# A change to a kernel

A Trainium2 kernel in raw Bass. Each change is traced through the code before it is run; then its result is given, and at the end why.

## The inputs

From the reference program:

~~~python
D_MODEL = 1024
BATCH = 1
SEQ = 1024
DEPTH = 1
GRID_W = 64
CTX_LEN = 256
HEAD_DIM = 64
N_HEADS_A = 8
N_KV_A = 2
GQA_GROUP = N_HEADS_A // N_KV_A
N_HEADS_B = 8
WIDTH_A = N_HEADS_A * HEAD_DIM
WIDTH_KV_A = N_KV_A * HEAD_DIM
WIDTH_B = N_HEADS_B * HEAD_DIM
MIX_WIDTH = WIDTH_A + WIDTH_B
IN_WIDTH = WIDTH_A + 2 * WIDTH_KV_A + 3 * WIDTH_B
WINDOW = 128
BLOCK_A = 128
NA_ROWS = 8
NA_COLS = 16
NA_Q_COLS = 16
NA_K_COLS = 32
N_EXPERTS = 32
TOP_K = 4
D_FF_EXPERT = D_MODEL
SWIGLU_LIMIT = 7.0
SWIGLU_ALPHA = 1.702
MOE_BLOCK = 128
ROPE_BASE = 10000.0
EPS = 1e-6
NEG_INF = -1e30
kernel_name = 'hybrid_window_natten_moe_dit_block'
_drawn_inputs = setup_inputs
def setup_inputs(seed: int = 0) -> dict:
    key = jax.random.key(seed)
    ks = jax.random.split(key, 22)
    f32 = jnp.float32
    def nrm(k, shape, s):
        return jax.random.normal(k, shape, f32) * s
    def gain(k, shape):
        return 1.0 + 0.05 * jax.random.normal(k, shape, f32)
    return {
        'x': nrm(ks[0], (BATCH, SEQ, D_MODEL), 1.0),
        'c': nrm(ks[1], (BATCH, D_MODEL), 1.0),
        'ctx': nrm(ks[2], (BATCH, CTX_LEN, D_MODEL), 1.0),
        'c_ctx': nrm(ks[3], (D_MODEL,), 1.0),
        'w_ada': nrm(ks[4], (DEPTH, D_MODEL, 6 * D_MODEL), 0.5 * D_MODEL ** -0.5),
        'b_ada': nrm(ks[5], (DEPTH, 6 * D_MODEL), 0.01),
        'g_pre_mix': gain(ks[6], (DEPTH, D_MODEL)),
        'g_post_mix': gain(ks[7], (DEPTH, D_MODEL)),
        'g_pre_ffn': gain(ks[8], (DEPTH, D_MODEL)),
        'g_post_ffn': gain(ks[9], (DEPTH, D_MODEL)),
        'w_in': nrm(ks[10], (DEPTH, D_MODEL, IN_WIDTH), D_MODEL ** -0.5),
        'g_grp_a': gain(ks[11], (DEPTH, WIDTH_A)),
        'g_grp_b': gain(ks[12], (DEPTH, WIDTH_B)),
        'sink_a': nrm(ks[13], (DEPTH, N_HEADS_A), 0.5),
        'rpb_b': nrm(ks[14], (DEPTH, N_HEADS_B, 2 * NA_ROWS - 1, 2 * NA_COLS - 1), 0.2),
        'w_out': nrm(ks[15], (DEPTH, MIX_WIDTH, D_MODEL), MIX_WIDTH ** -0.5),
        'w_router': nrm(ks[16], (DEPTH, D_MODEL, N_EXPERTS), D_MODEL ** -0.5),
        'b_router': nrm(ks[17], (DEPTH, N_EXPERTS), 0.01),
        'w_mlp1': nrm(ks[18], (DEPTH, N_EXPERTS, D_MODEL, 2 * D_FF_EXPERT), D_MODEL ** -0.5),
        'b_mlp1': nrm(ks[19], (DEPTH, N_EXPERTS, 2 * D_FF_EXPERT), 0.01),
        'w_mlp2': nrm(ks[20], (DEPTH, N_EXPERTS, D_FF_EXPERT, D_MODEL), D_FF_EXPERT ** -0.5),
        'b_mlp2': nrm(ks[21], (DEPTH, N_EXPERTS, D_MODEL), 0.01),
    }
def setup_inputs(seed=0):
    import zlib
    import numpy as np
    out = dict(_drawn_inputs(seed))
    spreads = {}
    factors = {'g_post_ffn': 3.78,
     'sink_a': 8.0,
     'rpb_b': 2.883,
     'b_router': 3.642,
     'b_mlp1': 8.0,
     'b_mlp2': 8.0}
    for name, (base, spread) in spreads.items():
        noise = np.random.default_rng([zlib.crc32(name.encode()), seed]).standard_normal(out[name].shape)
        drawn = base * np.exp(spread * noise) if base else spread * noise
        out[name] = __import__('jax').numpy.asarray(drawn.astype(out[name].dtype))
    for name, factor in factors.items():
        out[name] = (out[name] * factor).astype(out[name].dtype)
    return out
~~~

## The kernel

This version passes the check below. Parts that the changes do not touch are left out, as marked.

~~~python
import concourse.bass as bass
from concourse import mybir
from contextlib import ExitStack
import numpy as np
F32 = mybir.dt.float32
F32R = mybir.dt.float32r
BF16 = mybir.dt.bfloat16
I32 = mybir.dt.int32
U32 = mybir.dt.uint32
ALU = mybir.AluOpType
ACT = mybir.ActivationFunctionType
AX = mybir.AxisListType
P = 128
D = 1024
KD = D // P
SEQ, CTX = 1024, 256
T = SEQ // P
TC = CTX // P
HD = 64
# ... lines 20 to 25 left out
E, TOPK, FF = 32, 4, 1024
# ... lines 27 to 30 left out
UNIT = 512
# ... lines 32 to 38 left out
HALF = P // 2
PAIR_ROWS = P + HALF
PAIR_STEPS, SINGLE_STEPS = E + 1, 56
PAIR_SLOTS, SINGLE_SLOTS = PAIR_ROWS * PAIR_STEPS, P * SINGLE_STEPS
SLOTS = PAIR_SLOTS + SINGLE_SLOTS
PAIR_AT, SINGLE_AT, PAIR_COUNT, SINGLE_COUNT, TRIPLE_COUNT = 0, P, 2 * P, 2 * P + 1, 2 * P + 2
MIN_PAIRS = 2
CHUNKS = SLOTS // HALF
PAIR_CHUNKS = PAIR_SLOTS // HALF
GROUPS = TOPK * T
# ... lines 49 to 54 left out
THIRDS = ROW_HIGH + GROUPS
IOTA = THIRDS + E
# ... lines 57 to 60 left out
ROUTE_COLS = TRI + 2 * P
# ... lines 62 to 66 left out
def constants():
# ... lines 68 to 108 left out
    table = np.zeros((P, ROUTE_COLS), f)
# ... lines 110 to 128 left out
class Kernel:
    def __init__(self, nc, io):
        self.nc, self.io = nc, io
    def build(self):
        nc, io = self.nc, self.io
        with ExitStack() as ctx:
            self.semaphores = ctx.enter_context(ExitStack())
            self.psum = ctx.enter_context(nc.psum_tensor("psum", [P, 8, 512], F32))
            self.ident = ctx.enter_context(nc.sbuf_tensor("ident", [P, P], F32))
# ... lines 138 to 140 left out
            words = TOPK * T * E // 2
# ... lines 142 to 144 left out
            self.table = ctx.enter_context(nc.sbuf_tensor("step_table", [1, 2 * P + 3], I32))
# ... lines 146 to 154 left out
            with ExitStack() as until_middle:
                self.ring = until_middle.enter_context(nc.sbuf_tensor("ring", [P, 2, KD, UNIT], F32))
                with ExitStack() as until_attention:
                    qkv = lambda name, shape, dt=F32: until_attention.enter_context(nc.sbuf_tensor(name, shape, dt))
# ... lines 159 to 166 left out
            self.bias2 = ctx.enter_context(nc.sbuf_tensor("bias2", [E, D], F32))
            self.weights = ctx.enter_context(nc.sbuf_tensor("weights", [P, T, TOPK], F32))
            self.by_expert = ctx.enter_context(nc.sbuf_tensor("by_expert", [P, T, E], F32))
            self.dve_own = self.semaphores.enter_context(nc.semaphore("dve_own_late"))
            self.wring = ctx.enter_context(nc.sbuf_tensor("wring", [P, RING, KD, UNIT], F32))
# ... lines 172 to 177 stand in the diff
def scope(K, ctx):
    nc = K.nc
    sb = lambda name, shape, dt=F32: ctx.enter_context(nc.sbuf_tensor(name, shape, dt))
    sem = lambda name: K.semaphores.enter_context(nc.semaphore(name))
# ... lines 182 to 184 left out
    def link(ins):
        n[0] += 1
        ins.then_inc(sem, 1)
        engine.wait_ge(sem, base + n[0])
    link.count = n
    return link
def front(K):
    nc, io, ps, ring = K.nc, K.io, K.psum, K.ring
# ... lines 193 to 195 left out
    with ctx:
        sb, sem = scope(K, ctx)
# ... lines 198 to 257 left out
        LOW, HIGH = slice(HD, P), slice(0, HD)
# ... lines 259 to 267 left out
        def _(sp):
            sp.dma_start(crow[0:8, :], io["c"][0].rearrange("(k p) -> k p", p=P)).then_inc(c_loaded, 16)
            sp.dma_start(crow[8:16, :], io["c_ctx"].rearrange("(k p) -> k p", p=P)).then_inc(c_loaded, 16)
            sp.dma_start(K.ident[:, :], io["k_ident"]).then_inc(c_loaded, 16)
# ... lines 272 to 311 left out
        def _(pool):
# ... lines 313 to 324 left out
            pool.dma_start(K.skew_d.rearrange("q n k -> q (n k)"), io["k_zeros"].to_broadcast([GRID_W, BROWS * BW])).then_inc(skew_zeroed, 16)
# ... lines 326 to 331 left out
        def _(act):
# ... lines 333 to 335 left out
            def mean(t):
# ... lines 337 to 341 left out
                act.activation(stat[:, t, 1:2], stat[:, t, 0:1], ACT.Sqrt, bias=K.eps[:, :], scale=1.0 / D).then_inc(rms_done, 1)
# ... lines 343 to 355 left out
            for g, (u, kind, j, col, part, width) in enumerate(groups):
# ... lines 357 to 361 left out
                if kind in ("qa", "ka") and part < 2:
                    if rope >= 2:
                        act.wait_ge(rope_done, rope - 1)
                    act.activation(raw[:, rope % 2, :], ps[:, bank, :], ACT.Copy, scale=HD ** -0.5 if kind == "qa" else 1.0).then_inc(group_copied, 1)
# ... lines 366 to 378 left out
                act.activation(dst, ps[:, bank, 0:width], ACT.Copy, scale=HD ** -0.5 if kind == "qb" else 1.0).then_inc(group_copied, 1)
        @block.vector
        def _(dve):
            link = linker(dve, dve_own)
            dve.wait_ge(sig_done, 1)
            dve.tensor_tensor(csilu, crow, csig, ALU.mult).then_inc(silu_done, 1)
# ... lines 385 to 387 left out
            def ada(u):
                dve.wait_ge(ada_done, u + 1)
                row = modrow[0:2, u * UNIT:(u + 1) * UNIT]
                dve.tensor_tensor(row, ps[0:2, u % 2, :], row, ALU.add).then_inc(mod_done, 1)
            def scale(t):
                dve.wait_ge(rms_done, t + 1)
                link(dve.reciprocal(stat[:, t, 2:3], stat[:, t, 1:2]))
                dve.tensor_scalar(xin(t), xin(t), stat[:, t, 2:3], None, ALU.mult).then_inc(x_scaled, 1)
# ... lines 396 to 563 left out
def attention(K):
    nc, io, ps, ring = K.nc, K.io, K.psum, K.ring
    w_out = io["w_out"][0].rearrange("(k p) n -> p k n", p=P)
    ctx = ExitStack()
    with ctx:
        sb, sem = scope(K, ctx)
# ... lines 570 to 583 left out
        bias_loaded = [sem("bias_loaded0"), sem("bias_loaded1")]
# ... lines 585 to 601 left out
        def _(sp):
# ... lines 603 to 609 left out
            def load_bias(i, part, first):
                sp.wait_ge(bias_free, 2 * i + part + 1)
                for half in range(2):
                    src = K.bias_d.rearrange("q n k -> q (n k)")
                    src = bass.AP(tensor=src.tensor, offset=(first[half] + RPB_R * HEADS * part) * GRID_W, ap=[[BROWS * GRID_W, GRID_W], [RPB_R * GRID_W, HEADS], [1, LB]])
                    sp.dma_start(bias[GRID_W * half:GRID_W * (half + 1), HEADS * part:HEADS * part + HEADS, :], src).then_inc(bias_loaded[part], 16)
# ... lines 616 to 624 left out
            first = first_rows(0)
# ... lines 626 to 628 left out
            with sp.Fori(0, T - 1) as i:
                first = first_rows(i + 1)
# ... lines 631 to 644 left out
        def _(pool):
            pool.memset(zeros[:, :], 0.0).then_inc(zeros_set, 1)
            pool.dma_start(sink[:, :], io["sink_a"].to_broadcast([P, NHA])).then_inc(sink_loaded, 16)
            pool.sem_inc(bias_ready, 2)
            with pool.Fori(0, T) as i:
                pool.wait_ge(mask_b_loaded, 16 * i + 16)
                for part in range(2):
                    pool.wait_ge(bias_loaded[part], 32 * i + 32)
                    rows = bias[:, HEADS * part:HEADS * part + HEADS, :]
                    pool.tensor_tensor(rows, rows, mask_b[:, :].rearrange("p (a n) -> p a n", a=1).to_broadcast([P, HEADS, LB]), ALU.add).then_inc(bias_ready, 1)
# ... lines 655 to 657 left out
        def _(pe):
# ... lines 659 to 679 left out
            with pe.Fori(0, T) as i:
# ... lines 681 to 690 left out
                def values(s):
# ... lines 692 to 700 left out
                    for c in range(chunks):
                        row = (start >> 7) + c if c < local else None
# ... lines 703 to 719 left out
        def _(act):
# ... lines 721 to 723 left out
            def query(first, n, start):
                part, to, heads, source = q_piece(first, n)
                act.activation(qh[to, heads, :], source[part, :, bass.ds(start, P)], ACT.Copy).then_inc(q_high, 1)
# ... lines 727 to 733 left out
            with act.Fori(0, T) as i:
                next_start = act.value_load(tiles[0:1, bass.ds(i * TCOLS + (2 * TCOLS - 1), 1)], min_val=0, max_val=SEQ - P)
                def evacuate(s):
                    act.wait_ge(pt_done, i * NH + s + 1)
                    act.wait_ge(pv_done, i * NH + s + 1)
                    act.activation(PT[:, s % 2, 0:512], ps[:, 4, :], ACT.Copy).then_inc(pt_low, 1)
# ... lines 740 to 756 left out
        def _(dve):
# ... lines 758 to 768 left out
            def mask(s, at, link):
# ... lines 770 to 772 left out
                if s < NHA:
                    link(dve.tensor_tensor_reduce(S[:, s % 2, 0:keys(s)], flat[:, 128:768], mask_a[:, :], 1.0, sink[:, s:s + 1], ALU.add, ALU.max, mx[:, s, 0:1]))
                    dve.tensor_scalar(negm[:, s:s + 1], mx[:, s, 0:1], -1.0, None, ALU.mult).then_inc(s_masked, 1)
                else:
                    dve.tensor_tensor_reduce(S[:, s % 2, 0:LB], flat[:, 0:LB], bias[:, s - NHA, :], 1.0, NEG, ALU.add, ALU.max, mx[:, s, 0:1])
                    link(dve.tensor_tensor_reduce(S[:, s % 2, LB:LB + CTX], flat[:, LB:LB + CTX], zeros[:, :], 1.0, NEG, ALU.add, ALU.max, mx[:, s, 1:2]))
                    dve.tensor_scalar(negm[:, s:s + 1], mx[:, s, 0:1], mx[:, s, 1:2], -1.0, ALU.max, ALU.mult).then_inc(s_masked, 1)
# ... lines 780 to 788 left out
            with dve.Fori(0, T) as i:
# ... lines 790 to 795 left out
                def output(g):
# ... lines 797 to 806 left out
                    dve.tensor_tensor(o[:, g, :].rearrange("p (h d) -> p h d", h=NHA), ps[:, 6 + g, :].rearrange("p (h d) -> p h d", h=NHA), r, ALU.mult).then_inc(o_scaled, 1)
# ... lines 808 to 833 left out
def middle(K):
    nc, io, ps, ring = K.nc, K.io, K.psum, K.ring
    ctx = ExitStack()
    with ctx:
        sb, sem = scope(K, ctx)
        mix, xin = sb("mix", [P, 2, D]), sb("xres", [P, 2, D])
        mix_hi, mix_lo = sb("mix_hi", [P, 2, KD, P], F32R), sb("mix_lo", [P, 2, KD, P], F32R)
        out_hi, out_lo = sb("out_hi", [P, 2, KD, UNIT], F32R), sb("out_lo", [P, 2, KD, UNIT], F32R)
        h2T, h2T2 = sb("h2T", [P, KD, P]), sb("h2T2", [P, KD, P])
# ... lines 843 to 854 stand in the diff
        gate1, scale2, shift2, gain = sb("gate1", [P, D]), sb("scale2", [P, D]), sb("shift2", [P, D]), sb("gain", [P, 2, D])
        w_router, b_router = sb("w_router", [P, KD, E]), sb("b_router", [P, E])
        stat = sb("stat3", [P, T, 6])
        grp = sb("group_stat", [P, T, 3, 2])
        route = sb("route", [P, ROUTE_COLS])
# ... lines 860 to 862 left out
        chosen, before = sb("chosen", [P, T, E], BF16), sb("before", [P, T + 1, E], BF16)
# ... lines 864 to 867 left out
        at, at_rows = sb("at", [P, 6, E]), sb("at_rows", [P, 2, E])
# ... lines 869 to 871 left out
        slotf, sloti, split_i, split_f = sb("slotf", [P, GROUPS]), sb("sloti", [P, GROUPS], I32), sb("split_i", [P, 2, GROUPS], I32), sb("split_f", [P, 2, GROUPS])
        same = sb("same", [P, GROUPS, HALF], BF16)
        passed, ended = sb("passed", [P, 3, E]), sb("ended", [P, 3])
# ... lines 875 to 881 stand in the diff
        mix_loaded = [sem("mix_loaded0"), sem("mix_loaded1")]
        xr_loaded = [sem("xr_loaded0"), sem("xr_loaded1")]
        stored = [sem("stored0"), sem("stored1")]
        mt_done, mt_copied, proj_done, x1_done, h2_done, h2_shifted = (sem(n) for n in ("mt_done", "mt_copied", "proj_done", "x1_done", "h2_done", "h2_shifted"))
# ... lines 886 to 896 stand in the diff
        TABS = 3
        h2ts = [h2T, h2T2]
        w_high, w_low, mt_high, braw_loaded = sem("w_high"), sem("w_low"), sem("mt_high"), sem("braw_loaded")
        block = ctx.enter_context(nc.Block())
# ... lines 901 to 915 left out
        def _(pool):
            for dst, src in ((gate1, K.mod_d[0:1, 2 * D:3 * D]), (shift2, K.mod_d[0:1, 3 * D:4 * D]), (scale2, K.mod_d[0:1, 4 * D:5 * D])):
                pool.dma_start(dst[:, :], src.to_broadcast([P, D])).then_inc(rows_loaded, 16)
            pool.dma_start(gain[:, 0, :], io["g_post_mix"].to_broadcast([P, D])).then_inc(rows_loaded, 16)
            pool.dma_start(gain[:, 1, :], io["g_pre_ffn"].to_broadcast([P, D])).then_inc(rows_loaded, 16)
            pool.dma_start(w_router[:, :, :], io["w_router"][0].rearrange("(k p) n -> p k n", p=P)).then_inc(tabs_loaded, 16)
            pool.dma_start(b_router[:, :], io["b_router"].to_broadcast([P, E])).then_inc(tabs_loaded, 16)
            pool.dma_start(route[:, :], io["k_route"]).then_inc(tabs_loaded, 16)
            pool.wait_ge(w_low, 2 * KD)
            for part in range(3):
                rows = slice(E * part, E * part + E)
                pool.dma_start(braw[rows, :], io["b_mlp1"][0]).then_inc(braw_loaded, 16)
# ... lines 928 to 934 stand in the diff
            pool.wait_ge(tabs_loaded, 16 * TABS)
            for s in range(2):
                pool.wait_ge(stored[s], 32 * (T // 2))
        @block.tensor
        def _(pe):
            def to_columns(t):
# ... lines 941 to 945 left out
                for k in range(KD):
                    last = pe.transpose(ps[:, k // 4, (k % 4) * P:(k % 4 + 1) * P], mix[:, t % 2, k * P:(k + 1) * P], K.ident[:, :])
# ... lines 948 to 961 left out
            def route(t):
                pe.wait_ge(h2_shifted, t + 1)
# ... lines 964 to 977 left out
            for t in range(T):
# ... lines 979 to 982 left out
                route(t)
            pe.wait_ge(found, CHOSEN)
# ... lines 985 to 988 left out
            pe.matmul(ps[:, 7, 0:T * E], ones, flat(before[:, 0:T, :]), start=False, stop=True).then_inc(located, 1)
            pe.wait_ge(found, SPREAD)
            pe.matmul(ps[:, 6, 0:6 * E], triones[0:E, 1, :], spread[:, :, :].rearrange("p a n -> p (a n)"), start=True, stop=True).then_inc(located, 1)
            def locate(g):
# ... lines 993 to 1011 stand in the diff
            link = linker(act, act_own)
            def copy_h2(t):
# ... lines 1014 to 1016 left out
                act.activation(h2ts[t % 2][:, :, :].rearrange("p k n -> p (k n)"), ps[:, 0:2, :].rearrange("p b n -> p (b n)"), ACT.Copy).then_inc(h2t_copied, 1)
            def group_root(t):
# ... lines 1019 to 1021 left out
                act.activation(grp[:, t, 1, :], grp[:, t, 0, :], ACT.Sqrt, bias=K.eps[:, :], scale=1.0 / GROUP).then_inc(group_rms, 1)
            def weights_high(n):
                for k in range(KD):
                    act.activation(out_hi[:, n, k, :], ring[:, n, k, :], ACT.Copy, scale=K.colv[:, 40 + k:41 + k]).then_inc(w_high, 1)
            def mix_high(t):
# ... lines 1027 to 1029 left out
                act.activation(mix_hi[:, t % 2, :, :].rearrange("p k n -> p (k n)"), ps[:, 0:2, :].rearrange("p b n -> p (b n)"), ACT.Copy).then_inc(mt_high, 1)
# ... lines 1031 to 1035 left out
            for t in range(T):
# ... lines 1037 to 1043 left out
                act.activation(stat[:, t, 1:2], stat[:, t, 0:1], ACT.Sqrt, bias=K.eps[:, :], scale=1.0 / D).then_inc(rms1_done, 1)
# ... lines 1045 to 1048 left out
                act.activation(stat[:, t, 4:5], stat[:, t, 3:4], ACT.Sqrt, bias=K.eps[:, :], scale=1.0 / D).then_inc(rms2_done, 1)
            copy_h2(T - 1)
            act.wait_ge(found, SLOTTED)
            for g in range(ON_ACT):
                last = act.activation(apart[:, g, :], route[:, IOTA:IOTA + CHUNKS], ACT.Abs, scale=-1.0, bias=split_f[:, 0, ON_VECTOR + g:ON_VECTOR + g + 1])
            link(last)
# ... lines 1055 to 1063 stand in the diff
            def scale_mix(t):
                dve.wait_ge(group_rms, t + 1)
                link(dve.reciprocal(grp[:, t, 2, :], grp[:, t, 1, :]))
                for g in range(2):
                    rows = mix[:, t % 2, g * GROUP:(g + 1) * GROUP]
                    last = dve.tensor_scalar(rows, rows, grp[:, t, 2, g:g + 1], None, ALU.mult)
# ... lines 1070 to 1075 left out
            def weights_low(n):
                for k in range(KD):
                    dve.wait_ge(w_high, KD * n + k + 1)
                    dve.scalar_tensor_tensor(out_lo[:, n, k, :], ring[:, n, k, :], K.colv[:, 40 + k:41 + k], out_hi[:, n, k, :].bitcast(F32), ALU.mult, ALU.subtract).then_inc(w_low, 1)
# ... lines 1080 to 1087 left out
            row = lambda x: x.rearrange("p (a n) -> p a n", a=1)
# ... lines 1089 to 1101 left out
            def split_bias(part):
                rows = slice(E * part, E * part + E)
# ... lines 1104 to 1110 left out
                dve.tensor_copy(btab[rows, :], bpart[rows, :]).then_inc(btab_done, 1)
                if part < 2:
                    link(dve.tensor_tensor(brest[:, :], src[part][:, :], bpart[:, :], ALU.subtract))
# ... lines 1114 to 1120 stand in the diff
                    copy_mix(t + 1)
                if t + 2 < T:
                    scale_mix(t + 2)
# ... lines 1124 to 1129 left out
                link(dve.scalar_tensor_tensor(x1[:, s, :], ps[:, 2 + 2 * s:4 + 2 * s, :].rearrange("p b n -> p (b n)"), stat[:, t, 2:3], gate1[:, :], ALU.mult, ALU.mult))
                dve.wait_ge(xr_loaded[s], 16 * (t // 2 + 1))
                dve.tensor_tensor(x1[:, s, :], x1[:, s, :], xin[:, s, :], ALU.add).then_inc(x1_done, 1)
# ... lines 1133 to 1138 stand in the diff
                    split_bias(t - 2)
            choose(T - 1).then_inc(found, 1)
            dve.wait_ge(located, RANKED)
            link(dve.tensor_copy(count[:, :], ps[0:E, 7, T * E:T * E + 1]))
            link(dve.tensor_scalar(above[:, 0, :], route[0:E, ABOVE:ABOVE + HALVES], count[:, :], None, ALU.is_lt))
            link(dve.tensor_tensor(parts[:, :, :], above[:, :, :].to_broadcast([E, 3, HALVES]), route[0:E, STEPS:STEPS + 3 * HALVES].rearrange("p (a n) -> p a n", a=3), ALU.mult))
            link(dve.tensor_reduce(steps[:, :], parts[:, :, :], AX.X, ALU.add))
            for kind in range(3):
                last = dve.tensor_scalar(spread[:, kind, :], route[0:E, UPTO:UPTO + 2 * E], steps[:, kind:kind + 1], None, ALU.mult)
            last.then_inc(found, 1)
            dve.wait_ge(located, STARTED)
            link(dve.tensor_tensor(fits[:, :], route[:, THIRDS:THIRDS + E], ps[:, 6, 3 * E - 1:3 * E].to_broadcast([P, E]), ALU.is_le))
# ... lines 1151 to 1167 left out
            link(dve.tensor_tensor(shifted[:, :, :], shifted[:, :, :], wide(jump[:, :]), ALU.mult))
            link(dve.tensor_tensor(base[:, :, :], rank, wide(at_rows[:, 1, :]), ALU.add))
            link(dve.tensor_tensor(base[:, :, :], base[:, :, :], shifted[:, :, :], ALU.add))
            every = base[:, :, :].rearrange("p (a t) e -> p a (t e)", a=1).to_broadcast([P, TOPK, T * E])
            link(dve.tensor_tensor(prod[:, :, :, :].rearrange("p k t e -> p k (t e)"), K.pick[:, :, :, :].rearrange("p k t e -> p k (t e)"), every, ALU.mult))
# ... lines 1173 to 1175 left out
            link(dve.tensor_scalar(split_i[:, 1, :], sloti[:, :], HALF - 1, None, ALU.bitwise_and))
            dve.tensor_copy(split_f[:, :, :], split_i[:, :, :]).then_inc(found, 1)
            dve.wait_ge(found, SLOTTED)
            group = lambda x, n: x.rearrange("p (g a) -> p g a", a=1).to_broadcast([P, x.shape[1], n])
# ... lines 1180 to 1188 stand in the diff
            link(dve.tensor_reduce(ended[:, :], passed[:, :, :], AX.X, ALU.add))
            link(dve.scalar_tensor_tensor(ended[:, 1:2], ended[:, 1:2], later[:, :], ended[:, 2:3], ALU.add, ALU.add))
            dve.tensor_scalar(column[:, 0:2], ended[:, 0:2], float(E - 1), None, ALU.min).then_inc(found, 1)
            link(dve.tensor_scalar(pairs[:, 0:1], at[0:1, 0, E - 1:E], float(MIN_PAIRS), None, ALU.max))
            dve.tensor_tensor(rest[:, 0:1], at[0:1, 2, E - 1:E], pairs[:, 0:1], ALU.subtract)
            link(dve.tensor_tensor(triples[:, 0:1], pairs[:, 0:1], halves[0:1, :], ALU.min))
            link(dve.tensor_scalar(pairs[:, 1:2], pairs[:, 0:1], -1.0, None, ALU.add))
            link(dve.scalar_tensor_tensor(rest[:, 1:2], rest[:, 0:1], -2.0, pairs[:, 1:2], ALU.add, ALU.min))
            link(dve.tensor_tensor(triples[:, 1:2], triples[:, 0:1], rest[:, 1:2], ALU.min))
# ... lines 1198 to 1209 stand in the diff
SINGLE, PAIR, TRIPLE = 1, 2, 3
class Step:
# ... lines 1212 to 1228 left out
def experts(K):
    nc, io, ps = K.nc, K.io, K.psum
    w1 = io["w_mlp1"][0].rearrange("e (k p) n -> e p k n", p=P)
    w2 = io["w_mlp2"][0].rearrange("e (k p) n -> e p k n", p=P)
    CH = 2
# ... lines 1234 to 1238 left out
    with ctx:
        sb = lambda name, shape, dt=F32: ctx.enter_context(nc.sbuf_tensor(f"{name}_x", shape, dt))
        sem = lambda name: K.semaphores.enter_context(nc.semaphore(f"{name}_x"))
# ... lines 1242 to 1255 left out
        bias_loaded = sem("bias_loaded")
        w_loaded = [[sem(f"w_loaded{r}_{c}") for c in range(CH)] for r in range(RING)]
# ... lines 1258 to 1298 left out
        def wait_loaded(engine, st, u, c):
            engine.wait_ge(w_loaded[u % RING][c], 16 * ((NU // RING) * st.passes + u // RING + 1))
# ... lines 1301 to 1315 left out
        def _(sp):
# ... lines 1317 to 1329 left out
            first = Step(SINGLE, 0, 0, 0)
# ... lines 1331 to 1350 left out
            sp.dma_start(K.gate2[:, :], K.mod_d[0:1, 5 * D:6 * D].to_broadcast([P, D])).then_inc(K.late_loaded, 16)
            sp.dma_start(K.gain2[:, :], io["g_post_ffn"].to_broadcast([P, D])).then_inc(K.late_loaded, 16)
        @block.gpsimd
        def _(pool):
            counts = step_counts(pool)
            def slots(table, st):
                if st.kind == SINGLE:
                    at = nc.s_assert_within(st.s + counts[0], 1, SINGLE_STEPS - 1, skip_runtime_bounds_check_because="the singles and shorts of all experts are fewer than SINGLE_STEPS")
                    return table[:, bass.ds(2 * at + PAIR_CHUNKS, 1)]
                return table[:, bass.ds(3 * st.p, 2 * RMAX)].rearrange("p (r two) -> p r two", two=2)[:, :, 0]
# ... lines 1361 to 1364 left out
            first = Step(SINGLE, 0, 0, 0)
            pool.tensor_copy(token[:, 0:1], slots(K.token_of, first)).then_inc(gate_open, 1)
            pool.wait_ge(gate_open, 1)
            gather(first)
# ... lines 1369 to 1375 stand in the diff
            def body(st, kind):
                ahead = 2 if kind else 0
# ... lines 1378 to 1394 left out
                gate()
                for r in range(st.R):
                    rows = rows_in(st, r)
# ... lines 1398 to 1404 stand in the diff
            def piece(u, c):
                k = slice(KC * c, KC * (c + 1))
                act.activation(w_hi[:, u % HI, k, :], ring[:, u % RING, k, :], ACT.Copy).then_inc(hi_done, 1)
            def rows(st, r):
                act.wait_ge(xt_done, st.blocks + r + 1)
                here = ps[:, 6:8, :].rearrange("p b (k n) -> p (b k) n", n=P)
                if r == 0:
                    act.activation(x_hi[:, :, :].rearrange("p k n -> p (k n)"), ps[:, 6:8, :].rearrange("p b n -> p (b n)"), ACT.Copy).then_inc(xhi_done, 1)
                elif st.kind == PAIR:
                    act.activation(x_both[:, :, 0, 0:HALF], here[:, :, 0:HALF], ACT.Copy).then_inc(xhi_done, 1)
                else:
                    act.activation(x_both[:, :, :, 0:HALF], here.rearrange("p k (a n) -> p k a n", a=2), ACT.Copy).then_inc(xhi_done, 1)
            def other_part(st, n, r, bank):
# ... lines 1418 to 1421 left out
                if r == 1:
                    act.activation(low_part[0:HALF, slot, :], ps[HALF:P, bank, :], ACT.Copy).then_inc(low_copied, 1)
                else:
                    act.activation(low_part[HALF:P, slot, :], ps[0:HALF, bank, :], ACT.Copy).then_inc(low_copied, 1)
            def gate(st, j):
# ... lines 1427 to 1434 left out
                act.activation(sig[rows, j % 2, :], gates.rearrange("p (j two) -> p j two", two=2)[:, :, 0], ACT.Silu, scale=ALPHA).then_inc(sig_done, 1)
            def columns(st, j):
# ... lines 1437 to 1439 left out
                if r == 0:
                    act.activation(a_hi[:, 2 * n:2 * n + 2, :].rearrange("p k n -> p (k n)"), here, ACT.Copy, scale=1.0 / ALPHA).then_inc(ahi_done, 1)
                elif st.kind == PAIR:
                    act.activation(a_both[:, 2 * n:2 * n + 2, 0, 0:HALF], here.rearrange("p (k n) -> p k n", n=P)[:, :, 0:HALF], ACT.Copy, scale=1.0 / ALPHA).then_inc(ahi_done, 1)
                else:
                    act.activation(a_both[:, 2 * n:2 * n + 2, :, 0:HALF], here.rearrange("p (k a n) -> p k a n", a=2, n=HALF), ACT.Copy, scale=1.0 / ALPHA).then_inc(ahi_done, 1)
            def output(st, n):
# ... lines 1447 to 1450 left out
                act.activation(y[:, 0, h * UNIT:(h + 1) * UNIT], ps[:, down_bank(st, h, 0), :], ACT.Copy).then_inc(y_copied, 1)
            def ahead(st, nxt, u, c):
                at = (st, u) if u < st.units else (nxt, u - st.units)
                if at[0]:
                    wait_loaded(act, *at, c)
                    piece(at[1], c)
            def bank_of(st, n, r):
                return up_bank(st, n, r) if n < UP else down_bank(st, n - UP, r)
# ... lines 1459 to 1469 stand in the diff
                        gate(st, n - 1)
                    if n > UP:
# ... lines 1472 to 1528 left out
        def _(dve):
            counts = step_counts(dve)
            dve.sem_inc(lo_done, RING * CH)
# ... lines 1532 to 1534 left out
            dve.memset(xg[HALF:P, 1, :], 0.0).then_inc(unused_set, 1)
            dve.memset(sel_up[:, 1:3, HALF:P], 0.0).then_inc(sel_set, 1)
            link = linker(dve, K.dve_own)
            dve.tensor_tensor(expd[:, :, :], K.top[:, :, 0:TOPK], K.top[:, :, 0:1].to_broadcast([P, T, TOPK]), ALU.subtract).then_inc(weighed, 1)
# ... lines 1539 to 1547 left out
            def piece(st, u, c):
                k = slice(KC * c, KC * (c + 1))
                dve.wait_ge(hi_done, CH * (NU * st.passes + u) + c + 1)
                dve.tensor_tensor(w_lo[:, u % LO, k, :], ring[:, u % RING, k, :], w_hi[:, u % HI, k, :].bitcast(F32), ALU.subtract).then_inc(lo_done, 1)
            def rows(st, r):
# ... lines 1553 to 1557 left out
                elif st.kind == PAIR:
                    dve.tensor_tensor(x_both[:, :, 0, HALF:P], here[:, :, 0:HALF], x_both[:, :, 0, 0:HALF].bitcast(F32), ALU.subtract).then_inc(x_ready, 1)
                else:
                    dve.tensor_tensor(x_both[:, :, :, HALF:P], here.rearrange("p k (a n) -> p k a n", a=2), x_both[:, :, :, 0:HALF].bitcast(F32), ALU.subtract).then_inc(x_ready, 1)
# ... lines 1562 to 1571 left out
            def half_gate(st, n):
# ... lines 1573 to 1581 left out
                dve.scalar_tensor_tensor(act_o[rows, s, :], sig[rows, s, :], GATE_LIMIT, lin[rows, s, :], ALU.min, ALU.mult).then_inc(act_done, 1)
# ... lines 1583 to 1594 left out
            def gate(st, j):
# ... lines 1596 to 1603 left out
                dve.scalar_tensor_tensor(act_o[:, s, :], sig[:, s, :], GATE_LIMIT, lin[:, s, :], ALU.min, ALU.mult).then_inc(act_done, 1)
            def columns(st, j):
# ... lines 1606 to 1609 left out
                if r == 0:
                    dve.scalar_tensor_tensor(a_lo[:, k, :].rearrange("p k n -> p (k n)"), here, 1.0 / ALPHA,
                                             a_hi[:, k, :].bitcast(F32).rearrange("p k n -> p (k n)"), ALU.mult, ALU.subtract).then_inc(a_ready, 1)
                elif st.kind == PAIR:
                    dve.scalar_tensor_tensor(a_both[:, k, 0, HALF:P], here.rearrange("p (k n) -> p k n", n=P)[:, :, 0:HALF], 1.0 / ALPHA,
                                             a_both[:, k, 0, 0:HALF].bitcast(F32), ALU.mult, ALU.subtract).then_inc(a_ready, 1)
                else:
                    dve.scalar_tensor_tensor(a_both[:, k, :, HALF:P], here.rearrange("p (k a n) -> p k a n", a=2, n=HALF), 1.0 / ALPHA,
                                             a_both[:, k, :, 0:HALF].bitcast(F32), ALU.mult, ALU.subtract).then_inc(a_ready, 1)
            def select(st, chosen):
                for which, e in enumerate(chosen[1:] if st.kind == TRIPLE else ()):
                    dve.tensor_copy(sel_up[:, 2 + which, 0:HALF], onehot[:, bass.ds(e, 1)].to_broadcast([96, HALF]))
                col = onehot[:, bass.ds(chosen[0], 1)]
                if st.R == 2:
                    dve.tensor_copy(sel_up[:, 1, 0:HALF], col.to_broadcast([96, HALF]))
                dve.tensor_copy(sel_up[:, 0, :], col.to_broadcast([96, P])).then_inc(sel_up_ready, 1)
            def ahead(st, nxt, u, c):
                at = (st, u) if u < st.units else (nxt, u - st.units)
                if at[0]:
# ... lines 1629 to 1639 stand in the diff
                    if 1 <= n <= UP:
                        gate(st, n - 1)
                    if nxt or n + 1 < NU:
# ... lines 1643 to 1704 left out
        def _(pe):
# ... lines 1706 to 1721 left out
            def product(st, n, r, bank, hi, lo, both, nxt):
# ... lines 1723 to 1728 left out
                for c in range(CH):
# ... lines 1730 to 1733 left out
                    if r != 1:
                        pe.wait_ge(lo_done, CH * (NU * st.passes + u) + c + 1 + RING * CH)
# ... lines 1736 to 1750 left out
            first = Step(SINGLE, 0, 0, 0)
# ... lines 1752 to 1781 left out
def combine(K):
    nc, io = K.nc, K.io
    ctx = ExitStack()
    with ctx:
        sb, sem = scope(K, ctx)
# ... lines 1787 to 1797 left out
        ps = K.psum
        row_loaded = [[sem(f"row_loaded5_{s}_{k}") for k in range(TOPK)] for s in range(2)]
# ... lines 1800 to 1805 left out
        def _(sp):
            for t in range(T):
                for k in LATER:
                    if t >= 2:
                        sp.wait_ge(row_summed, (TOPK - ON_PE) * (t - 2) + k - ON_PE + 1)
# ... lines 1811 to 1842 left out
        def _(act):
            link = linker(act, act_own)
            def diagonals(t):
                if t >= 2:
                    act.wait_ge(row_summed, (TOPK - ON_PE) * (t - 1))
# ... lines 1848 to 1853 left out
            act.activation(byT[:, :, :].rearrange("p t n -> p (t n)"), ps[0:E, 0:2, :].rearrange("p b n -> p (b n)"), ACT.Copy).then_inc(by_copied, 1)
            for t in range(T):
# ... lines 1856 to 1859 left out
                act.activation(stat[:, t, 1:2], stat[:, t, 0:1], ACT.Sqrt, bias=K.eps[:, :], scale=1.0 / D).then_inc(rms_done, 1)
        @block.vector
        def _(dve):
            link = linker(dve, K.dve_own, K.dve_owned)
            def add(t):
                s = t % 2
                dve.wait_ge(row_summed, (TOPK - ON_PE) * (t + 1))
                for k in range(ON_PE):
                    dve.wait_ge(row_loaded[s][k], 16 * (t // 2 + 1))
                    sofar = acc[:, s, :] if k else ps[:, 2 + 2 * (t % 3):4 + 2 * (t % 3), :].rearrange("p b n -> p (b n)")
                    dve.scalar_tensor_tensor(acc[:, s, :], yg[:, s, k, :], weights[:, t, k:k + 1], sofar, ALU.mult, ALU.add).then_inc(row_taken, 1)
# ... lines 1871 to 1893 left out
    arrays, io = {}, {}
# ... lines 1895 to 1899 left out
        io[name] = nc.dram_tensor("in_" + name, a.shape, mybir.dt.from_np(a.dtype), kind="ExternalInput").ap()
# ... lines 1901 to 1904 left out
~~~

## The check

Each version is built for the chip and then run in the instruction-level simulator with its race detector on. The run must end, and the outputs must be finite and agree with the reference within bounds. A version can fail by a data race, a semaphore race, a deadlock, NaN or inf, wrong values, a read of memory that it has not written, or a refusal by the build. The simulator fills memory that was never written with NaN and refuses most reads of bytes that still belong to an earlier tile. The race detector takes semaphore waits and drains, with what follows from them, as order. Queue order serves between TensorE's matmuls and transposes, except in the row-tile case below; on another engine it does not order a compute instruction's write after an earlier compute instruction's read, whatever the distance. It also counts as data races, when nothing orders them, two engines on one PSUM bank and 32-partition quadrant, reads included; two matmuls from different row tiles of one tiling mode into one bank and quadrant; and two Pool instructions in which different Q7 cores both read or both write the same 16 partitions, the cores being counted from each operand's start partition. A wait on an engine's compute instruction covers its earlier compute instructions. Most reads of SBUF or PSUM bytes last written under another tensor's name are refused, padding included.

## Change 1, to the kernel above

~~~diff
--- before.py
+++ after.py
@@ -172,6 +172,7 @@
             words = self.wring[:, :, :, :].rearrange("p r k n -> p (r k n)")
             self.x1_rows = words[:, 0:T * D].rearrange("p (t d) -> p t d", d=D)
             self.gate2, self.gain2 = (words[:, (T + n) * D:(T + n + 1) * D] for n in range(2))
+            self.bias2_loaded = self.semaphores.enter_context(nc.semaphore("bias2_loaded"))
             self.late_loaded = self.semaphores.enter_context(nc.semaphore("late_loaded"))
             experts(self)
             combine(self)
@@ -843,12 +844,13 @@
         words = ring[:, :, :, :].rearrange("p a k n -> p (a k n)")
         braw, brest = (words[0:96, 2 * FF * n:2 * FF * (n + 1)] for n in range(2))
         bpart = words[0:96, 4 * FF:5 * FF].bitcast(BF16)
-        WHERE_W, PLACE_W, APART_W, PROD_W = GROUPS * CHUNKS // 2, GROUPS * HALF, 8 * CHUNKS, TOPK * T * E
+        ON_ACT = 12
+        WHERE_W, PLACE_W, APART_W, PROD_W = GROUPS * CHUNKS // 2, GROUPS * HALF, ON_ACT * CHUNKS // 2, TOPK * T * E
         edges = [0, WHERE_W, WHERE_W + PLACE_W, WHERE_W + PLACE_W + APART_W, WHERE_W + PLACE_W + APART_W + PROD_W]
         assert edges[-1] <= 2 * KD * UNIT
         where = words[:, edges[0]:edges[1]].bitcast(BF16).rearrange("p (g n) -> p g n", n=CHUNKS)
         place = words[:, edges[1]:edges[2]].bitcast(BF16).rearrange("p (g a n) -> p g a n", a=2, n=HALF)
-        apart = words[:, edges[2]:edges[3]].rearrange("p (g n) -> p g n", n=CHUNKS)
+        apart = words[:, edges[2]:edges[3]].bitcast(BF16).rearrange("p (g n) -> p g n", n=CHUNKS)
         prod = words[:, edges[3]:edges[4]].rearrange("p (k t e) -> p k t e", k=TOPK, t=T)
         x1, h2 = sb("x1", [P, 2, D]), sb("h2", [P, 2, D])
         squares = sb("squares3", [P, D])
@@ -875,7 +877,6 @@
         pairs, triples, rest = sb("pairs", [1, 2]), sb("triples", [1, 2]), sb("rest", [1, 2])
         column = sb("column", [P, 2])
         rowf, spare = sb("rowf", [P, CHUNKS]), sb("spare", [P, CHUNKS])
-        high = sb("high", [P, CHUNKS])
         btab = sb("btab", [96, 2 * FF], BF16)
         btab_done, btab_stored = sem("btab_done"), sem("btab_stored")
         rows_loaded, tabs_loaded = sem("rows_loaded"), sem("tabs_loaded")
@@ -886,11 +887,12 @@
         h2t_done, h2t_copied, logit_done, rms1_done, rms2_done = (sem(n) for n in ("h2t_done", "h2t_copied", "logit_done", "rms1_done", "rms2b_done"))
         logit_read = sem("logit_read")
         found, placed, located = sem("found"), sem("placed"), sem("located")
-        CHOSEN, SPREAD, SLOTTED, SAME, PLACED_HIGH, WHERE, COLUMNS = 1, 2, 3, 4, 5, 6, 8
-        PLACED_LOW, WHERE_ACT, HIGH = 1, 2, 3
-        RANKED, STARTED, TURNED, RECORDED = 1, 2, 3, 4
-        ON_ACT = 8
+        WHERE_PARTS = 4
+        CHOSEN, SPREAD, SLOTTED, SAME, PLACED_HIGH, WHERE, COLUMNS = 1, 2, 3, 4, 5, 6, 6 + WHERE_PARTS
+        PLACED_LOW, WHERE_ACT = 1, 2
+        RANKED, STARTED, RECORDED, TURNED = 1, 2, 3, 4
         ON_VECTOR = GROUPS - ON_ACT
+        PART = ON_VECTOR // WHERE_PARTS
         dve_own, act_own = sem("dve_own3"), sem("act_own3")
         group_rms, mix_scaled = sem("group_rms"), sem("mix_scaled")
         GROUP = NHA * HD
@@ -928,7 +930,8 @@
             pool.wait_ge(rows_loaded, 80)
             for t in range(T):
                 pool.wait_ge(h2_done, t + 1)
-                pool.tensor_tensor(h2[:, t % 2, :], h2[:, t % 2, :], shift2[:, :], ALU.add).then_inc(h2_shifted, 1)
+                if t + 1 < T:
+                    pool.tensor_tensor(h2[:, t % 2, :], h2[:, t % 2, :], shift2[:, :], ALU.add).then_inc(h2_shifted, 1)
                 pool.dma_start(K.x1_d[t * P:(t + 1) * P, :], x1[:, t % 2, :]).then_inc(stored[t % 2], 16)
                 pool.wait_ge(h2_shifted, t + 1)
                 pool.dma_start(K.h2_d[t * P:(t + 1) * P, :], h2[:, t % 2, :]).then_inc(stored[t % 2], 16)
@@ -993,19 +996,19 @@
                 pe.matmul(ps[:, 0, 0:CHUNKS], place[:, g, :, :].rearrange("p a n -> p (a n)"), where[:, g, :], start=(g == 0), stop=(g == GROUPS - 1))
             pe.wait_ge(placed, PLACED_LOW)
             pe.wait_ge(found, PLACED_HIGH)
-            for part in range(2):
+            for part in range(WHERE_PARTS):
                 pe.wait_ge(found, WHERE + part)
-                for g in range(part * ON_VECTOR // 2, (part + 1) * ON_VECTOR // 2):
+                for g in range(part * PART, (part + 1) * PART):
                     locate(g)
-            pe.wait_ge(found, COLUMNS)
-            for j in range(2):
-                last = pe.matmul(ps[0:1, 1, j * P:(j + 1) * P], column[:, j:j + 1], K.ident[:, :], start=True, stop=True)
-            last.then_inc(located, 1)
             pe.wait_ge(placed, WHERE_ACT)
             for g in range(ON_VECTOR, GROUPS):
                 last = None if g + 1 < GROUPS else pe.matmul(ps[:, 0, 0:CHUNKS], place[:, g, :, :].rearrange("p a n -> p (a n)"), where[:, g, :], start=False, stop=True)
                 if last is None:
                     locate(g)
+            last.then_inc(located, 1)
+            pe.wait_ge(found, COLUMNS)
+            for j in range(2):
+                last = pe.matmul(ps[0:1, 1, j * P:(j + 1) * P], column[:, j:j + 1], K.ident[:, :], start=True, stop=True)
             last.then_inc(located, 1)
         @block.scalar
         def _(act):
@@ -1055,9 +1058,6 @@
             act.wait_ge(found, SAME)
             act.activation(place[:, :, 1, :], same[:, :, :], ACT.Copy, scale=route[:, ROW_LOW:ROW_LOW + 1]).then_inc(placed, 1)
             act.activation(where[:, ON_VECTOR:GROUPS, :], apart[:, :, :], ACT.Relu, scale=-1.0, bias=route[:, TRI + P:TRI + P + 1]).then_inc(placed, 1)
-            act.wait_ge(located, RECORDED)
-            act.activation(high[0:HALF, :], ps[0:HALF, 0, 0:CHUNKS], ACT.Copy, scale=float(HALF)).then_inc(placed, 1)
-            act.activation(high[HALF:P, 0:CHUNKS - 1], ps[0:HALF, 0, 1:CHUNKS], ACT.Copy, scale=float(HALF)).then_inc(placed, 1)
         @block.vector
         def _(dve):
             link = linker(dve, dve_own)
@@ -1114,7 +1114,6 @@
             dve.wait_ge(tabs_loaded, 16 * TABS)
             link(dve.tensor_copy(triones[:, :, :].rearrange("p a n -> p (a n)"), route[:, TRI:TRI + 2 * P]))
             link(dve.memset(before[:, 0, :], 0.0))
-            dve.memset(high[HALF:P, CHUNKS - 1:CHUNKS], 0.0)
             link(dve.memset(rowf[HALF:P, CHUNKS - 1:CHUNKS], 0.0))
             for t in range(T):
                 if t + 1 < T:
@@ -1133,6 +1132,9 @@
                 dve.wait_ge(rms2_done, t + 1)
                 link(dve.reciprocal(stat[:, t, 5:6], stat[:, t, 4:5]))
                 dve.scalar_tensor_tensor(h2[:, s, :], x1[:, s, :], stat[:, t, 5:6], scale2[:, :], ALU.mult, ALU.mult).then_inc(h2_done, 1)
+                if t == T - 1:
+                    dve.wait_ge(h2_done, T)
+                    dve.tensor_tensor(h2[:, s, :], h2[:, s, :], shift2[:, :], ALU.add).then_inc(h2_shifted, 1)
                 if t:
                     link(choose(t - 1))
                 if t in (2, 3, 4):
@@ -1180,9 +1182,9 @@
             dve.tensor_tensor(same[:, :, :], row(route[:, IOTA:IOTA + HALF]).to_broadcast([P, GROUPS, HALF]), group(split_f[:, 1, :], HALF), ALU.is_equal).then_inc(found, 1)
             dve.wait_ge(found, SAME)
             dve.tensor_tensor(place[:, :, 0, :], same[:, :, :], group(route[:, ROW_HIGH:ROW_HIGH + GROUPS], HALF), ALU.mult).then_inc(found, 1)
-            for part in range(2):
-                some = slice(part * ON_VECTOR // 2, (part + 1) * ON_VECTOR // 2)
-                dve.tensor_tensor(where[:, some, :], row(route[:, IOTA:IOTA + CHUNKS]).to_broadcast([P, ON_VECTOR // 2, CHUNKS]), group(split_f[:, 0, some], CHUNKS), ALU.is_equal).then_inc(found, 1)
+            for part in range(WHERE_PARTS):
+                some = slice(part * PART, (part + 1) * PART)
+                dve.tensor_tensor(where[:, some, :], row(route[:, IOTA:IOTA + CHUNKS]).to_broadcast([P, PART, CHUNKS]), group(split_f[:, 0, some], CHUNKS), ALU.is_equal).then_inc(found, 1)
             now = route[:, TURN_NOW:TURN_NOW + 1]
             link(dve.tensor_tensor(passed[:, :, :], at[:, 0:6:2, :], now.rearrange("p (a n) -> p a n", a=1).to_broadcast([P, 3, E]), ALU.is_le))
             dve.tensor_scalar(later[:, :], now, halves[:, :], -float(E), ALU.is_ge, ALU.mult)
@@ -1198,12 +1200,12 @@
             dve.tensor_copy(K.table[:, TRIPLE_COUNT:TRIPLE_COUNT + 1], triples[:, 1:2])
             dve.tensor_copy(K.table[:, PAIR_COUNT:PAIR_COUNT + 1], pairs[:, 0:1])
             dve.scalar_tensor_tensor(K.table[:, SINGLE_COUNT:SINGLE_COUNT + 1], at[0:1, 2, E - 1:E], -1.0, triples[:, 1:2], ALU.add, ALU.subtract)
+            dve.wait_ge(located, RECORDED)
+            dve.scalar_tensor_tensor(rowf[0:HALF, :], ps[0:HALF, 0, 0:CHUNKS], float(HALF), ps[HALF:P, 0, 0:CHUNKS], ALU.mult, ALU.add)
+            link(dve.scalar_tensor_tensor(rowf[HALF:P, 0:CHUNKS - 1], ps[0:HALF, 0, 1:CHUNKS], float(HALF), ps[HALF:P, 0, 1:CHUNKS], ALU.mult, ALU.add))
+            link(dve.tensor_copy(rowf[HALF:P, 2:3 * E:3], rowf[HALF:P, PAIR_CHUNKS - 1:PAIR_CHUNKS - 1 + 2 * E:2]))
             dve.wait_ge(located, TURNED)
             dve.tensor_copy(K.table[:, 0:2 * P], ps[0:1, 1, 0:2 * P])
-            dve.wait_ge(placed, HIGH + 1)
-            dve.tensor_tensor(rowf[0:HALF, :], high[0:HALF, :], ps[HALF:P, 0, 0:CHUNKS], ALU.add)
-            link(dve.tensor_tensor(rowf[HALF:P, 0:CHUNKS - 1], high[HALF:P, 0:CHUNKS - 1], ps[HALF:P, 0, 1:CHUNKS], ALU.add))
-            link(dve.tensor_copy(rowf[HALF:P, 2:3 * E:3], rowf[HALF:P, PAIR_CHUNKS - 1:PAIR_CHUNKS - 1 + 2 * E:2]))
             link(dve.tensor_scalar(spare[:, :], rowf[:, :], 0.0, route[:, SPARE:SPARE + 1], ALU.is_equal, ALU.mult))
             link(dve.scalar_tensor_tensor(K.row_of[:, :], rowf[:, :], -1.0, spare[:, :], ALU.add, ALU.add))
             dve.tensor_scalar(K.token_of[:, :], K.row_of[:, :], SEQ - 1, None, ALU.bitwise_and)
@@ -1369,7 +1371,7 @@
             pool.memset(poolgate[:, :], 0.0).then_inc(gate_open, 1)
             pool.dma_start(onehot[:, :], io["k_onehot"]).then_inc(bias_loaded, 16)
             pool.dma_start(btab[:, :], K.btab_d).then_inc(bias_loaded, 16)
-            pool.dma_start(K.bias2[:, :], io["b_mlp2"][0]).then_inc(bias_loaded, 16)
+            pool.dma_start(K.bias2[:, :], io["b_mlp2"][0]).then_inc(K.bias2_loaded, 16)
             pool.dma_start(K.y_d[TOPK * SEQ:TOPK * SEQ + 1, 0:2], K.ident[0:1, 0:2]).then_inc(y_stored, 16)
             def gate():
                 pool.tensor_tensor(poolgate[:, 1:2], poolgate[:, 0:1], poolgate[:, 0:1], ALU.add).then_inc(gate_open, 1)
@@ -1398,7 +1400,7 @@
                     pool.indirect_dma_start(K.y_d, bass.IndirectOffsetOnAxis(ap=y_row[rows, r:r + 1], axis=0), y[rows, r, :], None).then_inc(y_stored, 16)
             last = program(counts, pool, body)
             pool.wait_ge(y_stored, 16 * last.blocks + 32)
-            pool.wait_ge(bias_loaded, 48)
+            pool.wait_ge(K.bias2_loaded, 16)
         @block.scalar
         def _(act):
             counts = step_counts(act)
@@ -1459,11 +1461,13 @@
             act.wait_ge(weighed, 1)
             act.activation(exps[:, :, :], expd[:, :, :], ACT.Exp).then_inc(weighed, 1)
             first = Step(SINGLE, 0, 0, 0)
+            for c in range(CH):
+                wait_loaded(act, first, 0, c)
+                piece(0, c)
             rows(first, 0)
-            for u in range(2):
-                for c in range(CH):
-                    wait_loaded(act, first, u, c)
-                    piece(u, c)
+            for c in range(CH):
+                wait_loaded(act, first, 1, c)
+                piece(1, c)
             def single(st, nxt):
                 for n in range(NU):
                     if 1 <= n <= UP:
@@ -1629,11 +1633,12 @@
                     piece(*at, c)
             K.dve_owned = link.count[0]
             first = Step(SINGLE, 0, 0, 0)
+            piece(first, 0, 0)
             rows(first, 0)
-            dve.wait_ge(bias_loaded, 48)
+            dve.wait_ge(bias_loaded, 32)
             dve.wait_ge(sel_set, 1)
             select(first, experts_of(dve, first, counts[0]))
-            for c in range(CH):
+            for c in range(1, CH):
                 piece(first, 0, c)
             def single(st, nxt, chosen):
                 for n in range(NU):
~~~

### Trace

1. The diff in order.
 - `bias2_loaded`: a new semaphore at kernel level.
 - `ON_ACT` goes from 8 to 12 and moves up; `apart` becomes BF16 with a new width `APART_W`.
 - `high` is removed.
 - Counts: `WHERE_PARTS = 4`, `COLUMNS = 6 + WHERE_PARTS`, `HIGH` gone, RECORDED and TURNED swapped, `PART` added.
 - Pool skips the `shift2` add for the last t; DVE does it, on `h2` and `h2_shifted`.
 - PE: four where parts, and the bank 0 group finishes before the bank 1 column matmuls.
 - ACT: the two `high` copies go. DVE: the `high` memset goes.
 - DVE: `where` in four parts; `rowf` is now computed straight from bank 0.
 - experts: the `bias2` DMA moves to its own semaphore, so the waits become 32 and 16.
 - ACT and DVE: weight pieces of step 0 start before `rows(first, 0)`.

2. Layout in `ring`. PAIR_SLOTS = 192·33 = 6336 and SINGLE_SLOTS = 128·56 = 7168, so SLOTS = 13504 and CHUNKS = 211. GROUPS = 32. WHERE_W = 3376, PLACE_W = 2048, APART_W = 12·211/2 = 1266, PROD_W = 1024. The edges are 0, 3376, 5424, 6690, 7714, against 8192 words. Viewed as BF16, `apart` has 2532 elements, which is 12 rows of 211. Does BF16 lose anything? `ACT.Abs` writes integer distances between a chunk number and the iota, at most about 211, and BF16 holds integers to 256 exactly. The Relu of one minus the distance stays 0 or 1. The layout closes.

3. `found` counts. CHOSEN 1, SPREAD 2, SLOTTED 3, SAME 4, PLACED_HIGH 5, four where parts at 6, 7, 8, 9, and the `column` write makes 10 = COLUMNS. ON_VECTOR = 20 and PART = 5: part 0 covers groups 0 to 4, part 2 covers 10 to 14, part 3 covers 15 to 19. PE waits `WHERE + part` = 6 to 9 for the same ranges. ACT supplies groups 20 to 31, with `split_f[:, 0, ON_VECTOR + g:...]` for g = 0..11. `locate(0)` carries `start=(g == 0)` and group 31 has `stop=True`. No group is missed.

4. `located` and `placed`. PE increments after group 31 (3 = RECORDED) and after the column matmuls (4 = TURNED). DVE waits RECORDED for bank 0 and TURNED for bank 1. `placed` ends at 2 = WHERE_ACT, and the old wait `HIGH + 1` is removed together with its increments. Does PE, blocked at COLUMNS, stop DVE? DVE produces `column` before its RECORDED wait, and PE produces RECORDED before its COLUMNS wait, so there is no cycle. DVE reads bank 0 while PE may write bank 1; those are different banks.

5. The last-row shift. Pool increments `h2_shifted` for t = 0..6 and DVE once for t = 7, total 8. DVE's own `dve.wait_ge(h2_done, T)` covers its write before the in-place add. `shift2` was loaded under `rows_loaded`, the same semaphore as the `scale2` that DVE already uses; the printed lines do not show DVE's wait. Could DVE's increment stand in for Pool's seventh? DVE for t = 7 follows the projection of row 7, while `route(6)` on PE waits for `h2_shifted` 7. If that projection is queued after `route(6)`, the order follows, since the Trainium skill's tensor-engine page states that matmuls complete in program order. The deciding lines 979 to 982 are left out; the loop ends with `route(t)`. Pool's last DMA waits for 8. Nothing printed opens a race here.

6. Bias loads. `bias_loaded` now receives onehot and btab, 32 in all, and DVE waits for 32. It is total completion of both, so no partial count is used. `bias2` is awaited by Pool at the end of experts with `K.bias2_loaded` 16, before combine. Each semaphore's full count is covered.

7. Prologue of experts. ACT does `wait_loaded(act, first, 0, c)` and `piece(0, c)` for c = 0, 1, then `rows`. DVE does `piece(first, 0, 0)` waiting `hi_done` 1, then `rows`, then piece c = 1 waiting `hi_done` 2. ACT's pieces depend only on loads and not on DVE's `rows`. DVE still increments `lo_done` in order, c = 0 then c = 1. No wait loops back.

8. The new `rowf` operands. The removed path copied `ps[0:HALF, 0, ...]` times 64 into SBUF `high` on ACT, then DVE added `high` (SBUF) and `ps[HALF:P, 0, ...]` (PSUM). Now:
 `dve.scalar_tensor_tensor(rowf[0:HALF, :], ps[0:HALF, 0, 0:CHUNKS], float(HALF), ps[HALF:P, 0, 0:CHUNKS], ALU.mult, ALU.add)`
 and a second one for `rowf[HALF:P, 0:CHUNKS - 1]`. Both tensor inputs are in PSUM bank 0, on partitions 0 to 63 and 64 to 127. Is that legal? The Trainium skill's PSUM page states that a VectorE instruction may take at most one tensor input from PSUM, and that with two the second reads as zeros with no error reported. Neither input is a pointer scalar, since each has 211 or 210 columns, so the exception does not apply.

9. Consequence in numbers. `place[:, :, 0, :]` carries the high factor and `place[:, :, 1, :]` the low factor, so the first 64 output partitions hold the high part and the last 64 the low part. With the second input read as zero, a row with high h and low l becomes 64·h instead of 64·h + l. `row_of` is 64·h − 1 plus the spare term, and rows with h = 0 look empty. `token_of` is `row_of` and 1023, so gathers and scatters take wrong tokens. The rest of that block holds: the column 210 memset of `rowf[HALF:P]` remains, `link` waits after the second write, and the strided copy follows that wait.

10. Other forms of failure at that place: no uninitialised bytes, since bank 0 is fully written for 128 partitions by 211 columns. A refusal by the builder is conceivable, but the cited behaviour is a silent zero, which points to values rather than refusal.

11. Weighing. Counts, layout, prologue and semaphores close, with one order resting on left-out lines. The two-PSUM-input instruction is met on every schedule, with no later repair. The forecast is wrong values from the lost low part of the row numbers; a refusal comes second, and a pass remains possible if the simulator reads both inputs.

Verdict before the run: it gives wrong values (chance of passing: 32 in 100).

### Result

The version was refused by the build.

~~~text
AssertionError: scalar_tensor_tensor: in0 and in1 cannot both be in PSUM; an instruction reads at most one non-scalar input from PSUM (copy one to SBUF first)
  line 1907, in kernel: Kernel(nc, io).build()
  line 166, in build: middle(self)
  line 1061, in middle: @block.vector
  line 1204, in _: dve.scalar_tensor_tensor(rowf[0:HALF, :], ps[0:HALF, 0, 0:CHUNKS], float(HALF), ps[HALF:P, 0, 0:CHUNKS], ALU.mult, ALU.add)
~~~

## Trying a fix

Step 8 found this fault: the message's line 1204, the `rowf[0:HALF, :]` write, has `in0` and `in1` in PSUM, and so has the next `rowf` write. A repair must put the scaled high part in SBUF first; `rowf` itself can hold it without restoring `high`.

~~~diff
--- before.py
+++ after.py
@@ -1202,6 +1202,8 @@
             dve.scalar_tensor_tensor(K.table[:, SINGLE_COUNT:SINGLE_COUNT + 1], at[0:1, 2, E - 1:E], -1.0, triples[:, 1:2], ALU.add, ALU.subtract)
             dve.wait_ge(located, RECORDED)
-            dve.scalar_tensor_tensor(rowf[0:HALF, :], ps[0:HALF, 0, 0:CHUNKS], float(HALF), ps[HALF:P, 0, 0:CHUNKS], ALU.mult, ALU.add)
-            link(dve.scalar_tensor_tensor(rowf[HALF:P, 0:CHUNKS - 1], ps[0:HALF, 0, 1:CHUNKS], float(HALF), ps[HALF:P, 0, 1:CHUNKS], ALU.mult, ALU.add))
+            dve.tensor_scalar(rowf[0:HALF, :], ps[0:HALF, 0, 0:CHUNKS], float(HALF), None, ALU.mult)
+            link(dve.tensor_scalar(rowf[HALF:P, 0:CHUNKS - 1], ps[0:HALF, 0, 1:CHUNKS], float(HALF), None, ALU.mult))
+            dve.tensor_tensor(rowf[0:HALF, :], rowf[0:HALF, :], ps[HALF:P, 0, 0:CHUNKS], ALU.add)
+            link(dve.tensor_tensor(rowf[HALF:P, 0:CHUNKS - 1], rowf[HALF:P, 0:CHUNKS - 1], ps[HALF:P, 0, 1:CHUNKS], ALU.add))
             link(dve.tensor_copy(rowf[HALF:P, 2:3 * E:3], rowf[HALF:P, PAIR_CHUNKS - 1:PAIR_CHUNKS - 1 + 2 * E:2]))
             dve.wait_ge(located, TURNED)
~~~

Each instruction now has at most one PSUM input. The first `link` covers both scaled writes before the in-place adds, and the second covers both adds before the strided copy. No buffer or cross-engine count is added, and column 210 keeps its zero. The remaining risk is a race hidden by the refusal, chiefly the shared `h2_shifted` or a left-out wait; a pass is likely. Chance of passing: 84 in 100.

The patched version passed the check.

The run confirms that staging the scaled high part in `rowf` removes the refusal, and that the rest of change 1 passes with it; the patched version was not run on a chip. It cures the fault. The scaled high part was not the only one that could be staged: with the low part in SBUF instead, the multiply and add would also have had one PSUM input. `high` and its ACT copies stay out, but the fused multiply and add is given up: four VectorE instructions replace two, with one more `link` wait. The race feared over `h2_shifted` was not reported.

## Why change 1 failed

The rule that decides the case is the builder's own: at most one non-scalar input of an instruction may lie in PSUM. The PSUM page of the Trainium skill, cited in step 8, gives the same limit for VectorE. Before the change, ACT's copies into SBUF `high` kept each addition to one PSUM input. The builder asserts while the program is built, so no wait or value was reached.

The trace in hindsight. Step 8 asked whether the operands were legal and cited the right rule, so the cause was found. The error lies in steps 10 and 11. Step 10 says "the cited behaviour is a silent zero, which points to values rather than refusal". It assumed that a silent outcome described by the page means that the builder lets the operands through, although the check lists a refusal by the build among the ways in which a version fails.

Step 9 traces wrong row numbers through `row_of` and `token_of`. Those values were not run, since no program was built. Step 11 leaves room for a pass "if the simulator reads both inputs", which also skips the build. The counts in steps 2 and 3 hold on recounting: 211 chunks, 2532 BF16 elements, and `COLUMNS` at 10. Step 5 left one order resting on left-out lines, and the patched version passed with that part unchanged.

To carry over. When a change adds an instruction or alters its operands, as by dropping a copy out of PSUM, count that instruction's non-scalar PSUM inputs. If there is more than one, forecast a refusal by the build, even where the Trainium skill describes a silent result.
